# A change to a kernel

A Trainium2 kernel in raw Bass. Each change is traced through the code before it is run; then its result is given, and at the end why.

## The inputs

From the reference program:

~~~python
D_MODEL = 1024
BATCH = 1
SEQ = 256
DEPTH = 2
DEC_BATCH = 8
DEC_SEQ = 16
PAST_LEN = 512
CHUNK = 64
QBLK = 128
N_MIXERS = 2
N_MLA = (DEPTH + 1) // 2
N_RET = DEPTH // 2
MLA_HEADS = D_MODEL // 128
QK_NOPE = 128
QK_ROPE = 64
V_HEAD = 128
Q_LORA = 3 * D_MODEL // 8
KV_LORA = D_MODEL // 4
MLA_SCALE = (QK_NOPE + QK_ROPE) ** -0.5
RET_HEADS = 4
RET_DK = D_MODEL // RET_HEADS
RET_DV = 2 * D_MODEL // RET_HEADS
FFN_DIM = 256 * ((8 * D_MODEL // 3 + 255) // 256)
EPS = 1e-6
ROPE_THETA = 10000.0
kernel_name = 'mla_retention_macaron_stream_step'
_drawn_inputs = setup_inputs
def setup_inputs(seed: int = 0) -> dict:
    key = jax.random.key(seed)
    ks = iter(jax.random.split(key, 40))
    D, F = D_MODEL, FFN_DIM
    def nrm(shape, scale=1.0):
        return jax.random.normal(next(ks), shape, jnp.float32) * scale
    def gain(shape):
        return 1.0 + 0.01 * jax.random.normal(next(ks), shape, jnp.float32)
    return {
        'x_prompt': nrm((BATCH, SEQ, D)),
        'x_sample': nrm((DEC_BATCH, DEC_SEQ, D)),
        'cache_ckv': nrm((N_MLA, DEC_BATCH, PAST_LEN, KV_LORA)),
        'cache_kpe': nrm((N_MLA, DEC_BATCH, PAST_LEN, QK_ROPE)),
        'state_ret': nrm((N_RET, DEC_BATCH, RET_HEADS, RET_DK, RET_DV)),
        'norm_ffn1': gain((DEPTH, D)),
        'w_ffn1_gate': nrm((DEPTH, D, F), D ** -0.5),
        'w_ffn1_up': nrm((DEPTH, D, F), D ** -0.5),
        'w_ffn1_down': nrm((DEPTH, F, D), F ** -0.5),
        'norm_mix': gain((DEPTH, D)),
        'w_dq': nrm((N_MLA, D, Q_LORA), D ** -0.5),
        'q_norm': gain((N_MLA, Q_LORA)),
        'w_uq': nrm((N_MLA, Q_LORA, MLA_HEADS * (QK_NOPE + QK_ROPE)), Q_LORA ** -0.5),
        'w_dkv': nrm((N_MLA, D, KV_LORA + QK_ROPE), D ** -0.5),
        'kv_norm': gain((N_MLA, KV_LORA)),
        'w_uk': nrm((N_MLA, KV_LORA, MLA_HEADS, QK_NOPE), KV_LORA ** -0.5),
        'w_uv': nrm((N_MLA, KV_LORA, MLA_HEADS, V_HEAD), KV_LORA ** -0.5),
        'w_o_mla': nrm((N_MLA, MLA_HEADS * V_HEAD, D), (MLA_HEADS * V_HEAD) ** -0.5),
        'w_ret_in': nrm((N_RET, D, 2 * RET_HEADS * RET_DK + 2 * RET_HEADS * RET_DV), D ** -0.5),
        'ret_gn': gain((N_RET, RET_HEADS * RET_DV)),
        'w_ret_out': nrm((N_RET, RET_HEADS * RET_DV, D), (RET_HEADS * RET_DV) ** -0.5),
        'norm_ffn2': gain((DEPTH, D)),
        'w_ffn2_gate': nrm((DEPTH, D, F), D ** -0.5),
        'w_ffn2_up': nrm((DEPTH, D, F), D ** -0.5),
        'w_ffn2_down': nrm((DEPTH, F, D), F ** -0.5),
        'norm_final': gain((D,)),
    }
def setup_inputs(seed=0):
    import zlib
    import numpy as np
    out = dict(_drawn_inputs(seed))
    spreads = {}
    factors = {'norm_ffn1': 6.905,
     'norm_mix': 3.635,
     'q_norm': 8.0,
     'kv_norm': 5.83,
     'ret_gn': 64.0,
     'norm_ffn2': 21.911,
     'norm_final': 31.365}
    for name, (base, spread) in spreads.items():
        noise = np.random.default_rng([zlib.crc32(name.encode()), seed]).standard_normal(out[name].shape)
        drawn = base * np.exp(spread * noise) if base else spread * noise
        out[name] = jnp.asarray(drawn.astype(out[name].dtype))
    for name, factor in factors.items():
        out[name] = (out[name] * factor).astype(out[name].dtype)
    return out
~~~

## The kernel

This version passes the check below. Parts that the changes do not touch are left out, as marked.

~~~python
import math
from contextlib import ExitStack
import concourse.bass as bass
import numpy as np
from concourse import mybir
from concourse.alu_op_type import AluOpType as ALU
F32 = mybir.dt.float32
F32R = mybir.dt.float32r
ACT = mybir.ActivationFunctionType
AX = mybir.AxisListType
P = 128
D_MODEL, SEQ, DEPTH, DEC_BATCH, DEC_SEQ, PAST_LEN = 1024, 256, 2, 8, 16, 512
CHUNK, QBLK = 64, 128
MLA_HEADS, NOPE, ROPE, Q_LORA, KV_LORA = D_MODEL // 128, 128, 64, 3 * D_MODEL // 8, D_MODEL // 4
MLA_SCALE = (NOPE + ROPE) ** -0.5
# ... lines 16 to 20 left out
T = SEQ + DEC_BATCH * DEC_SEQ
TT = T // P
KD = D_MODEL // P
KF = FFN_DIM // P
KQ = Q_LORA // P
KV = KV_LORA // P
SLOT = 2 * KD * P
UQ = 2 * (NOPE + ROPE)
# ... lines 29 to 38 left out
def stream_kernel(nc, a, out):
    ctx = ExitStack()
    with ctx:
# ... lines 42 to 49 left out
        def sem(name):
            if name not in sems:
                sems[name] = ctx.enter_context(nc.semaphore(name))
            return sems[name]
# ... lines 54 to 56 left out
        RAW = sb("RAW", [P, 2, SLOT])
        WH = sb("WH", [P, 2, SLOT], F32R)
        WL = sb("WL", [P, 2, SLOT], F32R)
# ... lines 60 to 63 left out
        var = sb("var", [P, T + TT])
# ... lines 65 to 67 left out
        bank = [ctx.enter_context(nc.psum_tensor(f"bank{i}", [P, 512], F32)) for i in range(8)]
# ... lines 69 to 81 left out
        def load(sp, c, s, pieces):
            if not (isinstance(c, int) and c < 2):
                sp.wait_ge(lo_done, c - 1)
            for (lo, hi), src in pieces:
                dst = RAW[:, s, lo:hi].rearrange("p (k n) -> p k n", n=src.shape[2])
                sp.dma_start(dst, src).then_inc(raw_in[s], 16)
        def cuts(s, width):
            if width != KQ * UQ:
                return [(lambda W: W[:, s, 0:width], RAW[:, s, 0:width])]
            raw = RAW[:, s, 0:width].rearrange("p (c n) -> p c n", n=NOPE + ROPE)
            n = 2 * KQ * NOPE
            return [(lambda W: W[:, s, 0:n].rearrange("p (c n) -> p c n", n=NOPE), raw[:, :, 0:NOPE]),
                    (lambda W: W[:, s, n:width].rearrange("p (c n) -> p c n", n=ROPE), raw[:, :, NOPE:])]
        def split_hi(act, c, s, turn, width):
# ... lines 96 to 98 left out
            for dst, src in cuts(s, width):
                ins = act.activation(dst(WH), src, ACT.Copy)
            ins.then_inc(hi_done, 1)
        def split_lo(dve, c, s, width):
            dve.wait_ge(hi_done, c + 1)
            for dst, src in cuts(s, width):
                ins = dve.tensor_tensor(dst(WL), src, dst(WH).bitcast(F32), ALU.subtract)
            ins.then_inc(lo_done, 1)
# ... lines 107 to 114 left out
        def norm_tile_dve(dve, s, m, g):
            dve.wait_ge(sem("xh"), m + (KD * s + 1))
            dve.scalar_tensor_tensor(tile(XL, m), tile(X, m), g, tile(XH, m).bitcast(F32),
                                     ALU.mult, ALU.subtract).then_inc(sem("xl"), 1)
        def norm_sums_pool(pool, s, base=0):
            pool.wait_ge(sem(f"x_ready{s}"), base + 1)
            pool.tensor_tensor(acc[:, :], X[:, 0, :], X[:, 0, :], ALU.mult).then_inc(sem("acc"), 1)
            with pool.Fori(1, KD) as m:
                pool.wait_ge(sem(f"x_ready{s}"), m + (base + 1))
                pool.wait_ge(sem("acc"), m + KD * s)
                pool.tensor_tensor(sq[:, 0, :], tile(X, m), tile(X, m), ALU.mult).then_inc(sem("sq"), 1)
                pool.wait_ge(sem("sq"), m + (KD - 1) * s)
                pool.tensor_tensor(acc[:, :], acc[:, :], sq[:, 0, :], ALU.add).then_inc(sem("acc"), 1)
# ... lines 128 to 134 left out
        def norm_root_dve(dve, s, columns=slice(0, T + TT)):
            dve.wait_ge(sem("sum_done"), s + 1)
            dve.tensor_scalar(var[:, columns], norm_ps[:, columns], 1.0 / D_MODEL, EPS, ALU.mult, ALU.add)\
               .then_inc(sem("var_done"), 1)
            dve.wait_ge(sem("var_done"), 2 * s + 1)
            dve.reciprocal(var[:, columns], var[:, columns]).then_inc(sem("var_done"), 1)
        def norm_root_act(act, s, columns=slice(0, T + TT)):
            act.wait_ge(sem("var_done"), 2 * s + 2)
            act.activation(rsb[:, columns], var[:, columns], ACT.Sqrt).then_inc(sem("rs"), 1)
# ... lines 144 to 183 left out
        def start_pool(pool):
            pool.memset(ones[:, :], 1.0).then_inc(sem("ones_set"), 1)
            for k in range(1, KD):
                pool.wait_ge(sem("sq"), k)
                pool.wait_ge(sem("acc"), k)
                pool.tensor_tensor(acc[:, :], acc[:, :], (sq[:, 0, :], upd[:, :])[k % 2], ALU.add).then_inc(sem("acc"), 1)
# ... lines 190 to 201 left out
        class Ffn:
# ... lines 203 to 309 left out
            def dve(self, dve):
                def gate_pair(i, widths):
                    for j in (0, 1):
# ... lines 313 to 316 left out
                        dve.tensor_tensor(gs[:, j, :], gate_ps[j][:, 0:T], rsb[:, 0:T], ALU.mult).then_inc(self.scaled, 1)
                        dve.wait_ge(self.silu_done, n + (self.n0 + 1))
                        dve.wait_ge(multiplied, c + 1)
                        dve.tensor_tensor(au[:, j, :], up_ps[j][:, 0:T], si[:, j, :], ALU.mult).then_inc(self.act_done, 1)
# ... lines 321 to 333 left out
                def down_pair(i, widths):
                    for q in (0, 1):
                        m = 2 * i + q
                        c = down(m, widths[q])
                        dve.scalar_tensor_tensor(upd[:, :], down_ps[q][:, 0:T], 0.5, rsb[:, 0:T], ALU.mult, ALU.mult)\
                           .then_inc(self.upd_done, 1)
                        dve.wait_ge(self.upd_done, m + (self.m0 + 1))
                        dve.tensor_tensor(tile(X, m), tile(X, m), upd[:, :], ALU.add).then_inc(self.x_ready, 1)
# ... lines 342 to 379 left out
        def end_dve(dve):
# ... lines 381 to 383 left out
            for t in (0, 2):
                dve.tensor_scalar(ytok[:, t, :], ytok[:, t, :], rsb[:, T + t:T + t + 1], None, ALU.mult).then_inc(sem("y_done0"), 1)
        def end_sp(sp):
            for t in range(TT):
                sp.wait_ge(sem(f"y_done{t % 2}"), t // 2 + 1)
                dst = out["y_prompt"][0, t * P:(t + 1) * P, :] if t < SEQ // P else \
                    out["y_sample"].rearrange("b s d -> (b s) d")
                sp.dma_start(dst, ytok[:, t, :]).then_inc(sem("stored"), 16)
# ... lines 392 to 396 left out
        LR = KV_LORA + ROPE
        with ExitStack() as r:
            mtab = sb("mtab", [P, P + 2 * T], F32, r)
            rot, mcos, msin = mtab[:, 0:P], mtab[:, P:P + T], mtab[:, P + T:P + 2 * T]
# ... lines 401 to 403 left out
            qp = sb("qp", [ROPE, MLA_HEADS, T], F32, r)
            ckvT = sb("ckvT", [P, KV, T], F32, r)
            kpT = sb("kpT", [ROPE, T], F32, r)
# ... lines 407 to 409 left out
            wukT = sb("wukT", [P, MLA_HEADS, KV_LORA], F32, r)
            qps = sb("qps", [ROPE, DEC_BATCH, MLA_HEADS, DEC_SEQ], F32, r)
            lat = sb("lat", [P, KV, DEC_BATCH, MLA_HEADS, DEC_SEQ], F32, r)
            with ExitStack() as r1:
# ... lines 414 to 417 left out
                pe_raw = sb("pe_raw", [P, T], F32, r1)
                pe_cos = sb("pe_cos", [P, T], F32, r1)
                pe_sin = sb("pe_sin", [P, T], F32, r1)
                rq = sb("rq", [P, T], F32, r1)
                rkv = sb("rkv", [P, T], F32, r1)
                acc_q = sb("acc_q", [P, T], F32, r1)
                acc_kv = sb("acc_kv", [P, T], F32, r1)
            with ExitStack() as r2:
                NCB = 4
                cc = sb("cc", [P, NCB, NC, KV_LORA], F32, r2)
                cp = sb("cp", [P, NCB, NC, ROPE], F32, r2)
# ... lines 429 to 438 left out
        class Mla:
# ... lines 440 to 450 left out
            def sp(self, sp):
# ... lines 452 to 460 left out
                sp.dma_start(mtab[:, :], a["c_mla"]).then_inc(sem("mtab_in"), 16)
# ... lines 462 to 471 left out
            def sp_attention(self, sp):
                sp.wait_ge(multiplied, self.c0 + 7)
                sp.wait_ge(sem("m_rope"), 3 + 3 * 4)
                for b in range(DEC_BATCH):
                    if b == NCB:
                        for t in range(TT):
                            sp.wait_ge(sem("m_tok"), t + 1)
                            for o, n, lo, hi in (("ckv", KV_LORA, 0, KV_LORA), ("kpe", ROPE, KV_LORA, LR)):
                                if t < SEQ // P:
                                    dst = out[f"new_{o}_prompt"][0, 0, t * P:(t + 1) * P, :]
                                else:
                                    dst = out[f"new_{o}_sample"][0].rearrange("b s d -> (b s) d")
                                sp.dma_start(dst, tok[:, t, lo:hi]).then_inc(sem("stored"), 16)
# ... lines 485 to 490 left out
            def pe(self, pe):
# ... lines 492 to 513 left out
                pe.wait_ge(sem("m_proj"), 2)
                projection(2, KD, XH, XL, two, False, q_sum)
                def rotate(n):
                    pe.wait_ge(sem("m_proj"), 6 + 3 * n)
                    if n == 0:
                        pe.wait_ge(sem("mtab_in"), 16)
                    if n >= 1:
                        pe.wait_ge(sem("m_turn_read"), n)
                    pe.matmul(misc_ps[:, 0:T], rot, pe_raw[:, :], start=True, stop=True).then_inc(sem("m_turned"), 1)
                for g in range(4):
                    q, s = 3 + g, (c0 + 3 + g) % 2
                    pe.wait_ge(lo_done, c0 + q + 1)
                    for part in range(3):
                        ps = (gate_ps, up_ps, down_ps)[part][q % 2]
                        def w(Wt, k):
                            lo = (2 * k + part if part < 2 else 2 * KQ + k) * P
                            return Wt[:, s, lo:lo + P]
                        pe.wait_ge(sem("m_proj"), self.proj_before(g, part))
                        if part == 1:
                            rotate(g)
                        if part == 1 and g == 0:
                            pe.wait_ge(sem("m_acc_kv"), KV)
                            pe.wait_ge(sem("m_var_q"), 1)
                            pe.matmul(norm_ps[:, 0:T], ones[:, :], acc_kv[:, :], start=True, stop=True).then_inc(sem("m_sskv"), 1)
                        for k in range(KQ):
                            if g == 0 and part == 0:
                                pe.wait_ge(sem("m_cql"), k + 1)
                            mm = product(pe, ps[:, 0:T], w, k, cqh[:, k, :], cql[:, k, :], k == 0, k == KQ - 1)
                        mm.then_inc(multiplied if part == 2 else sem("m_part0"), 1)
                rotate(4)
                self.pe_prompt(pe)
                self.pe_sample(pe)
                for g in range(KD // 2):
                    q = 7 + g
                    pe.wait_ge(lo_done, c0 + q + 1)
                    s = (c0 + q) % 2
                    if g >= 2:
                        pe.wait_ge(sem(f"x_ready{self.s + 1}"), 2 * g - 2)
                    for part, ps in enumerate((gate_ps[g % 2], up_ps[g % 2])):
                        def w(W, k):
                            return two(W[:, s, :], part, k)
                        for k in range(KD):
                            if g == 0 and part == 0:
                                pe.wait_ge(sem("m_ol"), MLA_HEADS + k // 4 + 1)
                            mm = product(pe, ps[:, 0:T], w, k, XH[:, k, :], XL[:, k, :], k == 0, k == KD - 1)
                        mm.then_inc(multiplied if part else sem("m_o_part0"), 1)
            def proj_before(self, g, part):
                if g == 0:
                    return (3, 4, 1)[part]
                if g == 1:
                    return (5, 6, 1)[part]
                return 6 + 3 * (g - 2) + part + 1
            def pe_prompt(self, pe):
                pe.wait_ge(sem("wuk_in"), 16)
                pe.wait_ge(sem("wuv_in"), 16)
                pe.wait_ge(sem("m_proj"), 6 + 12)
                for i, ps in enumerate((gate_ps[0], gate_ps[1], up_ps[0], up_ps[1])):
                    for e in range(2):
                        for t in range(KV):
                            h = 2 * i + e
                            mm = pe.transpose(ps[:, (e * KV + t) * P:(e * KV + t + 1) * P],
# ... lines 575 to 581 stand in the diff
                        mm = pe.matmul(ps[:, 0:512], ckvT[:, t, kt_ * P:(kt_ + 1) * P],
                                       wuv[:, t, half * 512:(half + 1) * 512], start=(t == 0), stop=(t == KV - 1))
                    mm.then_inc(sem("m_val"), 1)
                for t in range(TT):
                    ps = down_ps[t % 2]
                    pe.wait_ge(sem("m_val_out"), t + 1 if t < 2 else 2)
                    if t == 2:
                        pe.wait_ge(sem("m_tok"), 1)
                    for k in range(KV):
                        pe.transpose(ps[:, k * P:(k + 1) * P], ckvT[:, k, t * P:(t + 1) * P], ident[:, :])
                    pe.transpose(ps[:, KV_LORA:LR], kpT[:, t * P:(t + 1) * P], ident[0:ROPE, 0:ROPE]).then_inc(sem("m_tok_turned"), 1)
                def keys(h):
                    if h == 0:
                        pe.wait_ge(sem("m_wukT_out"), 4)
                    if h >= 2:
                        pe.wait_ge(sem("m_kn"), h - 1)
                    for t in range(KV):
                        mm = pe.matmul(gate_ps[h % 2][:, 0:SEQ], wuk[:, t, h * P:(h + 1) * P], ckvT[:, t, 0:SEQ],
                                       start=(t == 0), stop=(t == KV - 1))
                    mm.then_inc(sem("m_keys"), 1)
                def scores(h):
# ... lines 603 to 608 stand in the diff
                    at = 0
                    for blk in range(NP):
                        n, q0 = (blk + 1) * QBLK, blk * QBLK
                        pe.matmul(ps[:, at:at + n], qn[:, h, q0:q0 + QBLK], kn[:, h % 2, 0:n], start=True, stop=False)
                        pe.matmul(ps[:, at + n - CHUNK:at + n], mask_q[:, :], mask_k[:, :], start=False, stop=False,
                                  skip_group_check=True)
                        mm = pe.matmul(ps[:, at:at + n], qp[:, h, q0:q0 + QBLK], kpT[:, 0:n], start=False, stop=True)
                        at += n
                    mm.then_inc(sem("m_scores"), 1)
                def turn(h):
                    pe.wait_ge(sem("m_pr"), 2 * (h + 1))
                    if h < 2:
                        pe.wait_ge(sem("m_tok"), TT)
                    if h >= 2:
                        pe.wait_ge(sem("m_prT"), h - 1)
                    for i in range(SC // P):
                        mm = pe.transpose(down_ps[h % 2][:, i * P:(i + 1) * P], pr[:, h % 2, i * P:(i + 1) * P], ident[:, :])
                    mm.then_inc(sem("m_prTurned"), 1)
                def mix(h):
                    ps = (norm_ps, misc_ps)[h % 2]
                    pe.wait_ge(sem("m_prT"), h + 1)
                    if h < 2:
                        pe.wait_ge(sem("m_val_out"), 4)
                    if h >= 2:
                        pe.wait_ge(sem("m_ol"), h - 1)
                    at = 0
                    for blk in range(NP):
                        for k in range(blk + 1):
                            mm = pe.matmul(ps[:, blk * QBLK:(blk + 1) * QBLK], val[:, k, h * P:(h + 1) * P],
                                           prT[:, h % 2, at:at + P], start=(k == 0), stop=(k == blk))
                            at += P
                    mm.then_inc(sem("m_mixed"), 1)
                def sample_queries(i):
                    ps = (gate_ps[0], gate_ps[1], up_ps[0], up_ps[1])[i]
                    if i == 0:
                        pe.wait_ge(sem("m_kn"), MLA_HEADS)
                    if i == 2:
                        pe.wait_ge(sem("m_exp"), 2 * MLA_HEADS)
                    for t in range(KV):
                        for e in range(2):
                            h = 2 * i + e
                            mm = pe.matmul(ps[:, (t * 2 + e) * P:(t * 2 + e + 1) * P], wukT[:, h, t * P:(t + 1) * P],
# ... lines 651 to 664 left out
            def pe_sample(self, pe):
                def turn_cache(b):
# ... lines 667 to 672 left out
                    for t, ps in enumerate((gate_ps[0], gate_ps[1], up_ps[0])):
                        for k in range(NC):
                            if t < KV:
                                mm = pe.transpose(ps[:, k * P:(k + 1) * P], cc[:, b % NCB, k, t * P:(t + 1) * P], ident[:, :])
                            else:
                                mm = pe.transpose(ps[0:ROPE, k * P:(k + 1) * P], cp[:, b % NCB, k, :], ident[:, :])
                        mm.then_inc(sem("m_cturned"), 1)
                def scores(b):
# ... lines 681 to 688 left out
                    for ps, n, ks in ((up_ps[1], PAST_LEN, [kt[:, b % 2, 0, :], kt[:, b % 2, 1, :], kt[0:ROPE, b % 2, 2, :]]),
                                      (down_ps[0], DEC_SEQ, [ckvT[:, 0, new], ckvT[:, 1, new], kpT[:, new]])):
# ... lines 691 to 696 left out
                    if b == 0:
                        pe.wait_ge(sem("m_ol"), MLA_HEADS)
                    if b >= 1:
                        pe.wait_ge(sem("m_psT"), 2 * b)
                    for k in range(NC + 1):
                        ps = down_ps[1][:, k * P:(k + 1) * P] if k < NC else norm_ps[:, 0:P]
                        mm = pe.transpose(ps, ps_[:, b % 2, k * P:(k + 1) * P], ident[:, :])
                    mm.then_inc(sem("m_psTurned"), 1)
                def mix(b):
                    pe.wait_ge(sem("m_psT"), 2 * (b + 1))
                    if b >= 1:
                        pe.wait_ge(sem("m_olat"), b)
                    for t in range(KV):
                        for k in range(NC + 1):
                            lhs = cc[:, b % NCB, k, t * P:(t + 1) * P] if k < NC else tok[:, TT - 1, t * P:(t + 1) * P]
                            mm = pe.matmul(misc_ps[:, t * P:(t + 1) * P], lhs, psT[:, b % 2, k * P:(k + 1) * P],
                                           start=(k == 0), stop=(k == NC))
                    mm.then_inc(sem("m_smixed"), 1)
                for i in range(DEC_BATCH + 2):
                    if i >= 2:
                        turn(i - 2)
                    if 0 <= i - 1 < DEC_BATCH:
                        scores(i - 1)
                    if i < DEC_BATCH:
                        turn_cache(i)
                    if i >= 2:
                        mix(i - 2)
                pe.wait_ge(sem("m_olat"), DEC_BATCH)
                for i, ps in enumerate(down_ps):
                    for e in range(4):
                        h = 4 * i + e
                        for t in range(KV):
                            mm = pe.matmul(ps[:, e * P:(e + 1) * P], wuv[:, t, h * P:(h + 1) * P], lat[:, t, :, h, :],
                                           start=(t == 0), stop=(t == KV - 1))
                    mm.then_inc(sem("m_vout"), 1)
            def act(self, act):
                for q in range(3):
                    if q == 2:
                        act.wait_ge(sem("m_var_q"), 2)
                        act.activation(rq[:, :], var[:, 0:T], ACT.Sqrt).then_inc(sem("m_rq"), 1)
                    self.look_act(act, q)
# ... lines 738 to 747 stand in the diff
                for i, ps in enumerate((down_ps[0], down_ps[1], norm_ps, misc_ps)):
                    act.wait_ge(sem("m_val"), i + 1)
                    act.activation(val[:, i // 2, (i % 2) * 512:(i % 2 + 1) * 512], ps[:, :], ACT.Copy).then_inc(sem("m_val_out"), 1)
                for t in range(TT):
                    act.wait_ge(sem("m_tok_turned"), t + 1)
                    act.activation(tok[:, t, :], down_ps[t % 2][:, 0:LR], ACT.Copy).then_inc(sem("m_tok"), 1)
                def sample_queries(i):
                    act.wait_ge(sem("m_qlat"), i + 1)
                    ps = (gate_ps[0], gate_ps[1], up_ps[0], up_ps[1])[i]
                    for t in range(KV):
                        act.activation(lat[:, t, :, 2 * i:2 * i + 2, :].rearrange("p b e q -> p e b q"),
                                       ps[:, t * 2 * P:(t + 1) * 2 * P].rearrange("p (e b q) -> p e b q", e=2, b=DEC_BATCH),
                                       ACT.Copy).then_inc(sem("m_lat"), 1)
                for i in range(MLA_HEADS + 3):
                    if i == MLA_HEADS + 2:
                        for j in range(4):
                            sample_queries(j)
                    if i < MLA_HEADS:
                        act.wait_ge(sem("m_keys"), i + 1)
                        if i >= 2:
                            act.wait_ge(sem("m_scores"), i - 1)
                        act.activation(kn[:, i % 2, :], gate_ps[i % 2][:, 0:SEQ], ACT.Copy).then_inc(sem("m_kn"), 1)
                    h = i - 3
                    if h >= 0:
                        act.wait_ge(sem("m_mixed"), h + 1)
                        act.activation(XH[:, h, 0:SEQ], (norm_ps, misc_ps)[h % 2][:, 0:SEQ], ACT.Copy).then_inc(sem("m_oh"), 1)
                    h = i - 2
                    if 0 <= h < MLA_HEADS:
                        act.wait_ge(sem("m_prTurned"), h + 1)
                        if h >= 2:
                            act.wait_ge(sem("m_mixed"), h - 1)
                        act.activation(prT[:, h % 2, :], down_ps[h % 2][:, 0:SC], ACT.Copy).then_inc(sem("m_prT"), 1)
                    h = i - 1
                    if 0 <= h < MLA_HEADS:
                        act.wait_ge(sem("m_negmax"), h + 1)
                        if h >= 2:
                            act.wait_ge(sem("m_prTurned"), h - 1)
                        at = 0
                        for blk in range(NP):
                            n = (blk + 1) * QBLK
                            act.activation(pr[:, h % 2, at:at + n], up_ps[h % 2][:, at:at + n], ACT.Exp,
                                           bias=stat[:, h % 2, 2 + blk:3 + blk], scale=MLA_SCALE,
                                           accum_out=stat[:, h % 2, 4 + blk:5 + blk]).then_inc(sem("m_exp"), 1)
                            at += n
# ... lines 792 to 805 left out
                        at = PAST_LEN + b * DEC_SEQ
                        act.activation(ps_[:, b % 2, at:at + DEC_SEQ], down_ps[0][:, 0:DEC_SEQ], ACT.Exp,
                                       bias=stat[:, b % 2, 2:3], scale=MLA_SCALE,
                                       accum_out=stat[:, b % 2, 5:6]).then_inc(sem("m_sexp"), 1)
                    b = i
                    if b < DEC_BATCH:
                        for t in range(KV):
                            act.wait_ge(sem("m_cturned"), 3 * b + t + 1)
                            if b >= 2:
                                act.wait_ge(sem("m_sscores"), b - 1)
                            act.activation(kt[:, b % 2, t, :], gate_ps[t][:, :], ACT.Copy).then_inc(sem("m_kt_act"), 1)
                for i in range(2):
                    act.wait_ge(sem("m_vout"), i + 1)
                    act.activation(XH[:, 4 * i:4 * i + 4, SEQ:T], down_ps[i][:, :].rearrange("p (h n) -> p h n", h=4),
                                   ACT.Copy).then_inc(sem("m_oh"), 1)
                for q in range(7, 6 + KD // 2):
                    self.look_act(act, q)
                act.wait_ge(sem("stored"), 16 * 2 * TT)
                act.wait_ge(multiplied, self.c0 + self.N_CHUNKS)
                for m in range(KD):
                    norm_tile_act(act, self.s + 1, m, gain(KD * (self.s + 1) + m))
                self.look_act(act, 6 + KD // 2)
                norm_root_act(act, self.s + 1)
            def dve(self, dve):
                c0 = self.c0
                dve.wait_ge(sem("rs"), self.s + 1)
                targets = [cq[:, 0, :], cq[:, 1, :], cq[:, 2, :], ckv[:, 0, :], ckv[:, 1, :], pe_raw[:, :]]
                def root(ss, name, n):
                    dve.wait_ge(sem(ss), 1)
                    dve.tensor_scalar(var[:, 0:T], norm_ps[:, 0:T], 1.0 / n, EPS, ALU.mult, ALU.add).then_inc(sem(name), 1)
                    dve.wait_ge(sem(name), 1)
                    dve.reciprocal(var[:, 0:T], var[:, 0:T]).then_inc(sem(name), 1)
                for q in range(3):
                    for part in range(2):
                        t = 2 * q + part
                        if t == 5:
                            root("m_ssq", "m_var_q", Q_LORA)
                        dve.wait_ge(*((multiplied, c0 + q + 1) if part else (sem("m_part0"), q + 1)))
                        dve.tensor_tensor(targets[t], (gate_ps, up_ps)[part][q % 2][:, 0:T], rsb[:, 0:T], ALU.mult)\
                           .then_inc(sem("m_proj"), 1)
                    self.look_dve(dve, q)
                    for t in ((0, 1), (2,), ())[q]:
# ... lines 848 to 883 stand in the diff
                    if h >= 0:
                        dve.wait_ge(sem("m_oh"), h + 1)
                        dve.tensor_tensor(XL[:, h, 0:SEQ], (norm_ps, misc_ps)[h % 2][:, 0:SEQ], XH[:, h, 0:SEQ].bitcast(F32),
                                          ALU.subtract).then_inc(sem("m_ol"), 1)
                    h = i - 1
                    if 0 <= h < MLA_HEADS:
                        dve.wait_ge(sem("m_scores"), h + 1)
                        at = 0
                        for blk in range(NP):
                            n = (blk + 1) * QBLK
                            dve.tensor_reduce(stat[:, h % 2, blk:blk + 1], up_ps[h % 2][:, at:at + n], AX.X, ALU.max)\
                               .then_inc(sem("m_max"), 1)
                            at += n
                        dve.wait_ge(sem("m_max"), 2 * (h + 1))
                        dve.tensor_scalar(stat[:, h % 2, 2:4], stat[:, h % 2, 0:2], -MLA_SCALE, None, ALU.mult)\
                           .then_inc(sem("m_negmax"), 1)
                        dve.wait_ge(sem("m_exp"), 2 * (h + 1))
                        dve.reciprocal(stat[:, h % 2, 6:8], stat[:, h % 2, 4:6]).then_inc(sem("m_inv"), 1)
                        dve.wait_ge(sem("m_inv"), h + 1)
                        at = 0
                        for blk in range(NP):
                            n = (blk + 1) * QBLK
                            dve.tensor_scalar(pr[:, h % 2, at:at + n], pr[:, h % 2, at:at + n], stat[:, h % 2, 6 + blk:7 + blk],
                                              None, ALU.mult).then_inc(sem("m_pr"), 1)
                            at += n
                for i in range(DEC_BATCH + 2):
                    b = i - 1
                    if 0 <= b < DEC_BATCH:
                        st = stat[:, b % 2, :]
                        dve.wait_ge(sem("m_sscores"), b + 1)
                        dve.tensor_reduce(st[:, 0:1], up_ps[1][:, :], AX.X, ALU.max).then_inc(sem("m_smax"), 1)
                        dve.tensor_reduce(st[:, 1:2], down_ps[0][:, 0:DEC_SEQ], AX.X, ALU.max).then_inc(sem("m_smax"), 1)
                        dve.wait_ge(sem("m_smax"), 3 * b + 2)
                        dve.tensor_tensor(st[:, 3:4], st[:, 0:1], st[:, 1:2], ALU.max).then_inc(sem("m_smax"), 1)
                        dve.wait_ge(sem("m_smax"), 3 * b + 3)
                        dve.tensor_scalar(st[:, 2:3], st[:, 3:4], -MLA_SCALE, None, ALU.mult).then_inc(sem("m_snegmax"), 1)
                        dve.wait_ge(sem("m_sexp"), 2 * (b + 1))
                        dve.tensor_tensor(st[:, 6:7], st[:, 4:5], st[:, 5:6], ALU.add).then_inc(sem("m_sinv"), 1)
                        dve.wait_ge(sem("m_sinv"), 2 * b + 1)
                        dve.reciprocal(st[:, 7:8], st[:, 6:7]).then_inc(sem("m_sinv"), 1)
                        dve.wait_ge(sem("m_sinv"), 2 * b + 2)
                        dve.tensor_scalar(ps_[:, b % 2, :], ps_[:, b % 2, :], st[:, 7:8], None, ALU.mult).then_inc(sem("m_ps"), 1)
                    b = i
                    if b < DEC_BATCH:
                        dve.wait_ge(sem("m_cturned"), 3 * b + 3)
                        if b >= 2:
                            dve.wait_ge(sem("m_sscores"), b - 1)
                        dve.tensor_copy(kt[0:ROPE, b % 2, KV, :], up_ps[0][0:ROPE, :]).then_inc(sem("m_kt_dve"), 1)
                    b = i - 2
                    if b >= 0:
                        dve.wait_ge(sem("m_smixed"), b + 1)
                        dve.tensor_copy(lat[:, :, b, :, :].rearrange("p t h q -> p t (h q)"),
                                        misc_ps[:, 0:KV * P].rearrange("p (t n) -> p t n", t=KV))\
                           .then_inc(sem("m_olat"), 1)
                for i in range(2):
                    dve.wait_ge(sem("m_oh"), MLA_HEADS + i + 1)
                    dve.tensor_tensor(XL[:, 4 * i:4 * i + 4, SEQ:T], down_ps[i][:, :].rearrange("p (h n) -> p h n", h=4),
                                      XH[:, 4 * i:4 * i + 4, SEQ:T].bitcast(F32), ALU.subtract).then_inc(sem("m_ol"), 1)
                for g in range(KD // 2):
                    for part in range(2):
                        m = 2 * g + part
                        dve.wait_ge(*((multiplied, c0 + 7 + g + 1) if part else (sem("m_o_part0"), g + 1)))
                        dve.tensor_tensor(X[:, m, :], X[:, m, :], (gate_ps, up_ps)[part][g % 2][:, 0:T], ALU.add)\
                           .then_inc(sem(f"x_ready{self.s + 1}"), 1)
                    if g < KD // 2 - 1:
                        self.look_dve(dve, 7 + g)
                dve.wait_ge(sem("stored"), 16 * 2 * TT)
                for m in range(KD):
                    norm_tile_dve(dve, self.s + 1, m, gain(KD * (self.s + 1) + m))
                self.look_dve(dve, 6 + KD // 2)
                norm_root_dve(dve, self.s + 1)
            def pool(self, pool):
                pool.wait_ge(multiplied, self.c0)
                pool.memset(mask_q[:, :], 0.0).then_inc(sem("m_mask"), 1)
                pool.memset(mask_k[:, :], -1e30).then_inc(sem("m_mask"), 1)
                pool.wait_ge(sem("m_mask"), 2)
                pool.memset(mask_q[:, 0:CHUNK], 1.0).then_inc(sem("m_mask"), 1)
                for name, src, n, total, ready in (("q", cq, KQ, acc_q, 0), ("kv", ckv, KV, acc_kv, KQ)):
                    for t in range(n):
                        pool.wait_ge(sem("m_proj"), ready + t + 1)
                        if t:
                            pool.wait_ge(sem(f"m_acc_{name}"), t)
                        dst = sq[:, 0, :] if t else total[:, :]
                        pool.tensor_tensor(dst, src[:, t, :], src[:, t, :], ALU.mult)\
                            .then_inc(sem(f"m_sq_{name}" if t else f"m_acc_{name}"), 1)
# ... lines 969 to 974 stand in the diff
                for b in range(DEC_BATCH):
                    if b == 0:
                        pool.wait_ge(sem("m_prT"), MLA_HEADS)
                        pool.wait_ge(sem("m_ol"), MLA_HEADS)
                    if b >= 2:
                        pool.wait_ge(sem("m_psTurned"), b - 1)
                    pool.memset(ps_[:, b % 2, NEW], 0.0).then_inc(sem("m_zero"), 1)
                norm_sums_pool(pool, self.s + 1)
        HV, E, D = RET_DV, RET_DV // P, RET_DK // P
        PAIR = 2 * DEC_SEQ
        PAIRS = DEC_BATCH // 2
        N_NEW = D * (DEC_BATCH + 1)
        HC = 4 * P + P + 8
        DECAY, XI, ZETA = slice(0, 4 * P), slice(4 * P, 5 * P), 5 * P
        G16 = ZETA + 4
        with ExitStack() as r:
            rtab = sb("rtab", [P, 2, T], F32, r)
            rturn = sb("rturn", [P, 2, T], F32, r)
            hc = sb("hc", [P, HC], F32, r)
            rot4 = sb("rot4", [P, 4, T], F32, r)
            qT = sb("qT", [P, D, T], F32, r)
            kT = sb("kT", [P, D, T], F32, r)
            kz = sb("kz", [P, 4, RET_DK], F32, r)
            vt = sb("vt", [P, TT, HV], F32, r)
            gt = sb("gt", [P, 2, T], F32, r)
            sg = sb("sg", [P, E, T], F32, r)
            at_ = sb("at_", [P, 4 * P], F32, r)
            qz = sb("qz", [P, D, DEC_BATCH * PAIR], F32, r)
            st = sb("st", [P, DEC_BATCH, D, HV], F32, r)
            mark = sb("mark", [P, 5], F32, r)
            nsp = sb("nsp", [P, D, HV], F32, r)
            on = sb("on", [P, TT, HV], F32, r)
            rst = sb("rst", [P, 3, 4], F32, r)
            zf = sb("zf", [P, 2, T], F32, r)
            zh = sb("zh", [P, E, T], F32R, r)
            zl = sb("zl", [P, E, T], F32R, r)
        class Retention:
            PER = 8
            STORES = (16 * PAIRS, 16 * (PAIRS + 1))
            def __init__(self, s, c0):
                self.s, self.c0 = s, c0
                self.stored = (sem("r_stored0"), sem("r_stored1"))
# ... lines 1017 to 1197 left out
            def act_head(self, act, h):
# ... lines 1199 to 1228 left out
                act.activation(rst[:, 2, 0:TT], rst[:, 1, 0:TT], ACT.Sqrt).then_inc(sem("r_root"), 1)
# ... lines 1230 to 1243 left out
            def dve(self, dve):
                dve.wait_ge(sem("rs"), self.s + 1)
                for i in range(2):
                    dve.wait_ge(self.stored[i], 16)
                    ins = dve.tensor_tensor(rturn[:, i, :], rtab[:, i, :], rsb[:, 0:T], ALU.mult)
                    ins.then_inc(sem("r_rturn"), 1)
# ... lines 1250 to 1259 left out
            def dve_head(self, dve, h):
# ... lines 1261 to 1263 left out
                for i in range(2):
# ... lines 1265 to 1268 left out
                    dve.tensor_tensor(rot4[:, 0, :], x1[:, 0:T], cos, ALU.mult).then_inc(sem("r_rot"), 1)
                    dve.tensor_tensor(rot4[:, 1, :], x1[:, 0:T], sin, ALU.mult).then_inc(sem("r_rot"), 1)
                    dve.wait_ge(multiplied, c + (i + 1))
                    dve.tensor_tensor(rot4[:, 2, :], x2[:, 0:T], sin, ALU.mult).then_inc(sem("r_rot"), 1)
                    dve.tensor_tensor(rot4[:, 3, :], x2[:, 0:T], cos, ALU.mult).then_inc(sem("r_rot"), 1)
# ... lines 1274 to 1277 left out
                dve.tensor_tensor(at_[:, :], self.SCORES[:, :], hc[:, DECAY], ALU.mult).then_inc(sem("r_at"), 1)
                self.look_dve(dve, h, 3)
                dve.wait_ge(sem("r_sq"), TT * h + TT)
                dve.tensor_scalar(rst[:, 1, 0:TT], rst[:, 0, 0:TT], 1.0 / HV, EPS, ALU.mult, ALU.add).then_inc(sem("r_var"), 1)
                dve.wait_ge(sem("r_var"), 2 * h + 1)
                dve.reciprocal(rst[:, 1, 0:TT], rst[:, 1, 0:TT]).then_inc(sem("r_var"), 1)
                def gate(e):
# ... lines 1285 to 1290 left out
                    dve.tensor_tensor(gt[:, e % 2, :], self.G_BANKS[e][:, 0:T], rsb[:, 0:T], ALU.mult).then_inc(sem("r_gt"), 1)
                def new_states(part):
                    odd, d = part // D, part % D
                    dve.wait_ge(sem("r_new"), (4 + D) * h + (part + 1))
                    for j in range(PAIRS):
                        n = PAIRS * part + j
                        old = st[:, 2 * j + odd, d, :]
                        dve.scalar_tensor_tensor(old, old, hc[:, G16:G16 + 1], self.NEW_BANKS[n][:, :],
                                                 ALU.mult, ALU.add).then_inc(sem("r_ns"), 1)
                def z(e):
# ... lines 1301 to 1304 left out
                    dve.scalar_tensor_tensor(zf[:, e % 2, :], self.TURNED_O[e][:, 0:T], gains[:, bass.ds(E * h + (RET_GAIN + e), 1)],
                                             sg[:, e, :], ALU.mult, ALU.mult).then_inc(sem("r_z"), 1)
# ... lines 1307 to 1328 left out
                for m, ps in enumerate(self.OUT_BANKS):
# ... lines 1330 to 1333 left out
                    dve.tensor_tensor(X[:, m, :], X[:, m, :], ps[:, 0:T], ALU.add).then_inc(self.x_done, 1)
# ... lines 1335 to 1339 left out
            def pool(self, pool):
# ... lines 1341 to 1347 left out
                def wait_at_mark(i, count, value):
                    pool.wait_ge(count, value)
                    pool.tensor_tensor(mark[:, i:i + 1], ones[:, 0:1], ones[:, 0:1], ALU.mult).then_inc(sem("r_mark"), 1)
                with pool.Fori(0, RET_HEADS) as h:
# ... lines 1352 to 1356 left out
                    for i, dst in enumerate((qT, kT)):
                        pool.wait_ge(sem("r_rot"), 8 * h + (4 * i + 4))
                        pool.tensor_tensor(dst[:, 0, :], rot4[:, 0, :], rot4[:, 2, :], ALU.subtract).then_inc(sem("r_T"), 1)
                        pool.tensor_tensor(dst[:, 1, :], rot4[:, 1, :], rot4[:, 3, :], ALU.add).then_inc(sem("r_T"), 1)
                        if i == 0:
                            pool.wait_ge(sem("r_hc_in"), 16 * h + 16)
                            pool.wait_ge(sem("r_T"), 4 * h + 2)
                            for d in range(D):
                                def runs(x, n):
                                    return x.rearrange("p (j e n) -> p j e n", e=n, n=DEC_SEQ)
                                pool.tensor_tensor(runs(qz[:, d, :], 4)[:, :, 0:4:3, :], runs(qT[:, d, SEQ:T], 2),
                                                   runs(hc[:, XI], 2), ALU.mult).then_inc(sem("r_qz"), 1)
# ... lines 1369 to 1416 left out
def constants():
# ... lines 1418 to 1423 left out
    turn, half = np.zeros((P, P), f), ROPE // 2
    for base in range(0, P, ROPE):
# ... lines 1426 to 1428 left out
    cos, sin = angles(ROPE)
# ... lines 1430 to 1450 left out
OUTPUTS = [("y_prompt", (1, SEQ, D_MODEL)), ("y_sample", (DEC_BATCH, DEC_SEQ, D_MODEL)),
           ("new_ckv_prompt", (1, 1, SEQ, KV_LORA)), ("new_kpe_prompt", (1, 1, SEQ, ROPE)),
           ("new_state_prompt", (1, 1, RET_HEADS, RET_DK, RET_DV)),
           ("new_ckv_sample", (1, DEC_BATCH, DEC_SEQ, KV_LORA)), ("new_kpe_sample", (1, DEC_BATCH, DEC_SEQ, ROPE)),
# ... lines 1455 to 1467 left out
~~~

## The check

Each version is built for the chip and then run in the instruction-level simulator with its race detector on. The run must end, and the outputs must be finite and agree with the reference within bounds. A version can fail by a data race, a semaphore race, a deadlock, NaN or inf, wrong values, a read of memory that it has not written, or a refusal by the build. The simulator fills memory that was never written with NaN and refuses most reads of bytes that still belong to an earlier tile.

## Change 1, to the kernel above

~~~diff
--- before.py
+++ after.py
@@ -575,7 +575,7 @@
                                               wuk[:, t, h * P:(h + 1) * P], ident[:, :])
                     mm.then_inc(sem("m_wukT"), 1)
                 pe.wait_ge(sem("m_ckvT"), KV)
-                pe.wait_ge(sem("m_rope"), 3 + 3 * 4)
+                pe.wait_ge(sem("m_rope"), 3)
                 for i, ps in enumerate((down_ps[0], down_ps[1], norm_ps, misc_ps)):
                     kt_, half = i // 2, i % 2
                     for t in range(KV):
@@ -603,6 +603,7 @@
                     pe.wait_ge(sem("m_kn"), h + 1)
                     if h == 0:
                         pe.wait_ge(sem("m_mask"), 3)
+                        pe.wait_ge(sem("m_rope"), 3 + 3 * 4)
                     if h >= 2:
                         pe.wait_ge(sem("m_exp"), 2 * (h - 1))
                     ps = up_ps[h % 2]
@@ -738,10 +739,11 @@
                     for t in ((0, 1), (2,), ())[q]:
                         act.wait_ge(sem("m_proj"), t + 1)
                         act.activation(cqh[:, t, :], cq[:, t, :], ACT.Copy, scale=gain(Q_GAIN + t)).then_inc(sem("m_cqh"), 1)
-                act.wait_ge(sem("m_var_kv"), 2)
-                act.activation(rkv[:, :], var[:, 0:T], ACT.Sqrt).then_inc(sem("m_rkv"), 1)
                 for q in range(3, 7):
                     self.look_act(act, q)
+                    if q == 3:
+                        act.wait_ge(sem("m_var_kv"), 2)
+                        act.activation(rkv[:, :], var[:, 0:T], ACT.Sqrt).then_inc(sem("m_rkv"), 1)
                 for i, ps in enumerate((gate_ps[0], gate_ps[1], up_ps[0], up_ps[1])):
                     act.wait_ge(sem("m_wukT"), i + 1)
                     act.activation(wukT[:, 2 * i:2 * i + 2, :].rearrange("p h n -> p (h n)"), ps[:, :], ACT.Copy).then_inc(sem("m_wukT_out"), 1)
@@ -848,36 +850,34 @@
                         dve.wait_ge(sem("m_cqh"), t + 1)
                         dve.scalar_tensor_tensor(cql[:, t, :], cq[:, t, :], gain(Q_GAIN + t), cqh[:, t, :].bitcast(F32),
                                                  ALU.mult, ALU.subtract).then_inc(sem("m_cql"), 1)
-                def rope(n, outs):
+                def turned_by_sin(n):
                     if n == 0:
                         dve.wait_ge(sem("mtab_in"), 16)
-                    dve.wait_ge(sem("m_proj"), 6 + 3 * n)
+                    else:
+                        dve.wait_ge(sem("m_rope"), 3 * n)
                     dve.wait_ge(sem("m_turned"), n + 1)
                     dve.tensor_tensor(pe_sin[:, :], misc_ps[:, 0:T], msin, ALU.mult).then_inc(sem("m_turn_read"), 1)
-                    dve.tensor_tensor(pe_cos[:, :], pe_raw[:, :], mcos, ALU.mult).then_inc(sem("m_rope"), 1)
-                    dve.wait_ge(sem("m_turn_read"), n + 1)
-                    dve.wait_ge(sem("m_rope"), 3 * n + 1)
-                    for lo, dst in outs:
-                        ins = dve.tensor_tensor(dst, pe_cos[lo:lo + ROPE, :], pe_sin[lo:lo + ROPE, :], ALU.add)
-                        ins.then_inc(sem("m_rope"), 1 if len(outs) == 2 else 2)
-                rope(0, [(ROPE, kpT[:, :])])
+                turned_by_sin(0)
                 dve.wait_ge(sem("m_rq"), 1)
-                root("m_sskv", "m_var_kv", KV_LORA)
                 for g in range(4):
                     q = 3 + g
                     for part in range(3):
                         dve.wait_ge(*((multiplied, c0 + q + 1) if part == 2 else (sem("m_part0"), 3 + 2 * g + part + 1)))
+                        if part == 2:
+                            dve.wait_ge(sem("m_rope"), 3 * g + 1)
                         dst = qn[:, 2 * g + part, :] if part < 2 else pe_raw[:, :]
                         dve.tensor_tensor(dst, (gate_ps, up_ps, down_ps)[part][q % 2][:, 0:T], rq[:, :], ALU.mult)\
                            .then_inc(sem("m_proj"), 1)
                     if g < 3:
                         self.look_dve(dve, q)
                     if g == 0:
+                        root("m_sskv", "m_var_kv", KV_LORA)
+                    turned_by_sin(g + 1)
+                    if g == 1:
                         dve.wait_ge(sem("m_rkv"), 1)
                         for t in range(KV):
                             dve.scalar_tensor_tensor(ckvT[:, t, :], ckv[:, t, :], gain(KV_GAIN + t), rkv[:, :],
                                                      ALU.mult, ALU.mult).then_inc(sem("m_ckvT"), 1)
-                    rope(g + 1, [(0, qp[:, 2 * g, :]), (ROPE, qp[:, 2 * g + 1, :])])
                 self.look_dve(dve, 6)
                 for i in range(MLA_HEADS + 3):
                     h = i - 3
@@ -969,6 +969,19 @@
                         if t:
                             pool.wait_ge(sem(f"m_sq_{name}"), t)
                             pool.tensor_tensor(total[:, :], total[:, :], sq[:, 0, :], ALU.add).then_inc(sem(f"m_acc_{name}"), 1)
+                for n in range(5):
+                    outs = [(0, qp[:, 2 * n - 2, :]), (ROPE, qp[:, 2 * n - 1, :])] if n else [(ROPE, kpT[:, :])]
+                    if n == 0:
+                        pool.wait_ge(sem("mtab_in"), 16)
+                    else:
+                        pool.wait_ge(sem("m_rope"), 3 * n)
+                    pool.wait_ge(sem("m_proj"), 6 + 3 * n)
+                    pool.tensor_tensor(pe_cos[:, :], pe_raw[:, :], mcos, ALU.mult).then_inc(sem("m_rope"), 1)
+                    pool.wait_ge(sem("m_rope"), 3 * n + 1)
+                    pool.wait_ge(sem("m_turn_read"), n + 1)
+                    for lo, dst in outs:
+                        pool.tensor_tensor(dst, pe_cos[lo:lo + ROPE, :], pe_sin[lo:lo + ROPE, :], ALU.add)\
+                            .then_inc(sem("m_rope"), 1 if len(outs) == 2 else 2)
                 pool.wait_ge(sem("m_rope"), 3 + 3 * 4)
                 pool.tensor_copy(qps[:, :, :, :], qp[:, :, SEQ:T].rearrange("p h (b q) -> p b h q", b=DEC_BATCH))\
                     .then_inc(sem("m_qps"), 1)
~~~

### Trace

1. The diff in order.
- PE `pe_prompt`: the wait before the value matmuls falls from `m_rope` 15 to `m_rope` 3. These matmuls write `down_ps[0]`, `down_ps[1]`, `norm_ps` and `misc_ps`.
- PE `scores(0)`: gains `m_rope` 15.
- ACT: the `rkv` root moves from before `look_act(3)` to after it.
- DVE: `rope` becomes `turned_by_sin`, touching `misc_ps`, `pe_sin` and `m_turn_read`. Its `m_proj` wait is gone, and a wait on `m_rope` 3n is added. The kv `root` and the `ckvT` writes move later, and part 2 waits `m_rope` 3g+1.
- Pool: five trips of `pe_cos` product and add into `kpT` and `qp`, counting `m_rope`.

2. `m_rope` count. Trip 0 adds 1 then 2, giving 3. Trip 1 adds 1, 1, 1, giving 6. Trip 4 ends at 15. Pool is the only incrementer, each product waits for 3n, and each add waits for 3n+1. The thresholds 3, 3g+1, 3n and 15 each name one state. The two adds of one trip increment from one in-order queue, so no wait can be met by another engine's increment.

3. Can `pe_raw` be overwritten early? DVE part 2 of g writes it. Its readers are rotation g on PE and product g on Pool. `m_rope` >= 3g+1 covers Pool (1, 4, 7, 10). `turned_by_sin(g)` ran earlier on DVE and waited `m_turned` g+1, which covers PE. Pool's read of the new value waits `m_proj` 6+3n: 6 for n=0, and 9 for n=1, which is the count after part 2 of g=0. Closed on both sides.

4. `pe_sin` and `pe_cos`. DVE writes `pe_sin` for n after `m_rope` 3n, which means the adds of n-1 are done. Pool reads it after `m_turn_read` n+1. Pool rewrites `pe_cos` after `m_rope` 3n. The Trainium skill's GPSIMD page warns that consecutive Pool instructions are no barrier between its cores. Here the add reads partitions 64 to 127 and writes 0 to 63, but `pool.wait_ge(sem("m_rope"), 3 * n + 1)` stands between product and add, and 3n stands before the next product. Both buffers are ordered.

5. Operand legality on Pool. `pe_cos`, `pe_raw`, `mcos`, `pe_sin`, `kpT` and `qp` are all SBUF tensors in F32, so PSUM is not touched. `misc_ps` stays with DVE. The input start partition 64 with output start 0 is the shape the DVE code used. The Trainium skill does not say that Pool refuses it.

6. Is there a cycle? For g=0, DVE runs `turned_by_sin(0)`, which needs rotation 0 and therefore `m_proj` 6, already given. Pool product 0 needs `m_proj` 6 and gives `m_rope` 1, so part 2 can go. PE issues `m_sskv` in part 1 after `m_acc_kv` 2, which Pool gives before its new loop. DVE runs part 2, `look_dve(3)` and `root`. ACT runs `look_act(3)` before waiting `m_var_kv` 2, so it does not hold back the split that `look_dve(3)` asks for. Next, `turned_by_sin(1)` needs `m_rope` 3 (Pool, from `m_turn_read` 1) and `m_turned` 2 (PE, from `m_proj` 9 and `m_turn_read` 1). PE's part 0 of g=1 needs `m_proj` 5. The middle trip g=2 needs `m_rope` 7 before part 2 and `m_turned` 4 afterwards, and both follow in the same way. The last, `turned_by_sin(4)`, needs `m_rope` 12 and `m_turned` 5 from `rotate(4)`, which needs `m_proj` 18 and `m_turn_read` 4. The look bodies are left out, but their position relative to the rotation is unchanged on DVE. No cycle appears.

7. `var` and `norm_ps`. The kv `root` overwrites `var` after DVE has waited `m_rq` 1, so the Sqrt for `rq` has read it. The root's read of `norm_ps` precedes `m_var_kv` 2, then `m_rkv`, then `m_ckvT`, which PE awaits before `norm_ps` is rewritten. Safe.

8. What did the old `m_rope` 15 wait protect in `pe_prompt`? `kpT` needs only 3, since trip 0 writes it. `qp` is first read in `scores`, where 15 now stands. The third item is a bank: the fourth value product writes `misc_ps[:, 0:512]`, while `turned_by_sin(4)` reads `misc_ps[:, 0:T]` with T=384. Formerly the last add followed that read, so 15 implied the read was complete.

9. Does another wait order that read now? PE after `rotate(4)` waits `wuk_in`, `wuv_in`, `m_proj` 18, `m_ckvT` 2 and `m_rope` 3. `m_proj` 18 comes from part 2 of g=3, before `turned_by_sin(4)` in DVE order. `m_ckvT` 2 comes from g=1. `m_rope` 3 comes from trip 0. `m_turn_read` is awaited only up to 4, in `rotate(4)`, and the value 5 is awaited by Pool alone. The loop from `for i, ps in enumerate((down_ps[0], down_ps[1], norm_ps, misc_ps))` to its matmul is printed in full and has no wait. The four wukT groups precede it without a printed wait on ACT's copies, and such waits would concern ACT, whose wukT copies do not follow DVE's last read.

10. Can they meet in time? PE runs sixteen transposes and six 512-column matmuls before `misc_ps`. DVE meanwhile must see `m_rope` 12, which now depends on Pool's adds of trip 3, and `m_turned` 5. Whatever the usual timing, no edge leads from the DVE read to the PE write. The Trainium skill's PSUM page says a TensorE write and a VectorE read of one bank and quadrant need a semaphore, and that an overlap is a collision.

11. Other PE banks: the `down_ps` reads of g=2 and g=3 part 2 are at or before `m_proj` 18, so those two are covered. `qps` on Pool still follows `m_rope` 15. ACT's reads of `misc_ps` for `val` follow `m_val`.

12. Weighing: counts, cycles, operands and buffers hold, while the WAR pair on `misc_ps` between rotation 4's reader and the fourth value matmul has lost its only edge. The race detector should report this missing order before any output comparison, so a data race is the forecast.

Verdict before the run: it fails with a data race (chance of passing: 5 in 100).

### Result

The version failed with a data race.

~~~text
PsumBankConflict: PSUM bank conflict (core 0): PE WRITE(bank7) and the earlier DVE READ(bank7) both use PSUM bank 7, partitions 0-31, and nothing orders them: the earlier instruction is DVE instruction #193 and engine PE is only synchronized with DVE instructions through #192.
Prior Instruction I-2244 : DVE TensorTensor wait:S[m_turned]>=5 out=[dt.float32@pe_sin_set:[[384, 128], [1, 384]]] in=[dt.float32@bank7_set:[[512, 128], [1, 384]], dt.float32@mtab_set+512:[[896, 128], [1, 384]]] op=AluOpType.mult  update:S[m_turn_read]++1
Current Instruction I-4215 :  PE Matmult out=[dt.float32@bank7_set:[[512, 128], [1, 512]]] in=[dt.float32@wuv_set+512:[[2048, 128], [1, 512]], dt.float32@ckvT_set+128:[[768, 128], [1, 128]]] start_tensor_calc=True stop_tensor_calc=False tile_size=(128, 128) tile_position=(0, 0) 
~~~

## Trying a fix

Step 9 found it: bank7 is `misc_ps`, DVE #193 is the `pe_sin` product of `turned_by_sin(4)`, and PE's order with DVE stops at #192. Lowering the `m_rope` wait removed the edge; PE needs `m_turn_read` 5, only where the loop reaches `misc_ps`.

~~~diff
--- before.py
+++ after.py
@@ -579,4 +579,6 @@
                 for i, ps in enumerate((down_ps[0], down_ps[1], norm_ps, misc_ps)):
                     kt_, half = i // 2, i % 2
+                    if i == 3:
+                        pe.wait_ge(sem("m_turn_read"), 5)
                     for t in range(KV):
                         mm = pe.matmul(ps[:, 0:512], ckvT[:, t, kt_ * P:(kt_ + 1) * P],
~~~

The fifth `m_turn_read` comes from the conflicting read itself. It needs `m_rope` 12 and `rotate(4)`, both independent of this matmul, so no cycle arises. The main risk is hidden storage: tensors opened under `r2` reuse `r1` addresses, and if `val` or `kn` lies over `pe_sin` or `pe_cos`, ACT could now write before Pool's last add. Those lines are left out, so some doubt remains. Chance of passing: 77 in 100.

The patched version failed with a data race.

~~~text
RaceCondition: Single-core race (core 0)
WRITE(val) without proper synchronization with prior op READ(pe_sin) which is Pool instruction #53, but this WRITE is only synchronized with Pool instructions through #48.
Prior Instruction I-642 :  PL TensorTensor out=[dt.float32@qp_set+2688:[[3072, 64], [1, 384]]] in=[dt.float32@pe_cos_set+24576:[[384, 64], [1, 384]], dt.float32@pe_sin_set+24576:[[384, 64], [1, 384]]] op=AluOpType.add  update:S[m_rope]++1
Current Instruction I-1103 : ACT Activation wait:S[m_val]>=1 out=[dt.float32@val_set:[[2048, 128], [1, 512]]] in=[dt.float32@bank4_set:[[512, 128], [1, 512]], 0, 1, 0] func=ActivationFunctionType.Copy  update:S[m_val_out]++1
~~~

### A second try, on top of the first

The first fault is gone: the `misc_ps` conflict is no longer reported, and a fault that it hid now shows. Pool's op is the last `qp` add: its output offset 2688 is 7 x 384, so it reads `pe_sin` in trip 4 and brings `m_rope` to 15. ACT's op is the first `val` copy, after `m_val` 1. `pe_sin` belongs to `r1`, closed before `r2` opens, so `val` likely reuses its bytes. Formerly `m_rope` 15 on PE preceded every value matmul, and `m_val` carried that order to ACT. With the lowered threshold the copy is ordered only through Pool #48, while the add is #53. The copy itself must wait for 15. A wait there spares the matmuls, which write PSUM, and also covers ACT's later writes to reused bytes.

~~~diff
--- before.py
+++ after.py
@@ -751,4 +751,6 @@
                     act.activation(wukT[:, 2 * i:2 * i + 2, :].rearrange("p h n -> p (h n)"), ps[:, :], ACT.Copy).then_inc(sem("m_wukT_out"), 1)
                 for i, ps in enumerate((down_ps[0], down_ps[1], norm_ps, misc_ps)):
+                    if i == 0:
+                        act.wait_ge(sem("m_rope"), 3 + 3 * 4)
                     act.wait_ge(sem("m_val"), i + 1)
                     act.activation(val[:, i // 2, (i % 2) * 512:(i % 2 + 1) * 512], ps[:, :], ACT.Copy).then_inc(sem("m_val_out"), 1)
~~~

Count 15 follows Pool's last reads of `pe_cos` and `pe_sin`, and through `m_proj` DVE's last use of `rq`. ACT's later `tok`, `kn` and `pr` writes inherit the order. Pool's adds need `rotate(4)` and DVE, which need nothing from ACT after the wukT copies, so no cycle shows. The first wait stays necessary for `misc_ps`. A further hidden overlap in left-out allocations is the remaining risk. Chance of passing: 88 in 100.

The patched version passed the check.

The run confirms both waits together; the ACT wait was not run alone, nor was the patched version run on a chip. The patch cures both faults. The fourth value matmul gives up its overlap with DVE's last `misc_ps` read, and ACT's value copies theirs with Pool's last adds. PE's `tok` transposes wait on those copies, so the `m_rope` 15 in `scores(0)` is now implied. That `r1` and `r2` place the bytes stays a guess about left-out lines.

## Why change 1 failed

Two engines on one PSUM bank and quadrant need a semaphore between them, as step 10 says. Before the change, DVE's last read of the bank preceded the last `rope` add, which PE awaited; counting the fifth `m_turn_read` restores that order, since DVE alone increments it, once per read. On a chip an overlap raises a collision and corrupts reads, so a chip is exposed to harm.

The second fault is in SBUF. Bytes that a tensor shares with an older one may be written only after the older one's last use of them, on whichever engine that use runs. Before the change the last add ran on DVE, and PE's wait for 15 passed its completion on to ACT through `m_val`. The change moved the add to Pool and lowered that wait together. The race report on `val` against `pe_sin` shows that the two share bytes, so the ACT wait supplies a needed edge.

The trace in hindsight. Step 9 decided the forecast, by listing PE's waits after `rotate(4)` and finding `m_turn_read` 5 awaited by Pool alone; the recounts in step 10 hold. Step 8's list of what the old wait protected is incomplete, and step 4's "Both buffers are ordered" and step 12's "buffers hold" are false: the second run shows `pe_sin` unprotected against ACT's writes to `val`. Of ACT's accesses, step 11 looked only at reads. Step 6 rested on left-out look bodies; the patched version ran to its end, so no deadlock arose there. The first result bears out step 10: the message names a missing order, not an overlap in time.

To carry over. When a semaphore wait is lowered because one operand is ready earlier, list every read and write the old value implied was finished, in PSUM banks and SBUF buffers that this engine, or an engine that takes its order from it, goes on to use.
